# A change to a kernel

A Trainium2 kernel in raw Bass. Each change is traced through the code before it is run; then its result is given, and at the end why.

## The inputs

From the reference program:

~~~python
D_MODEL = 1024
BATCH = 1
SEQ = 256
DEPTH = 1
DEC_BATCH = 8
DEC_SEQ = 1
PAST_LEN = 256
PAGE_SIZE = 128
H_A = 4
DK_A = 128
DV_A = 128
W_A = H_A * DV_A
HGRN_CHUNK = 64
H_B = 4
DK_B = 64
DV_B = 2 * DK_B
QK_B = H_B * 2 * DK_B
W_B = H_B * DV_B
Q_BLOCK = 128
NEG_INF = -1e30
N_EXPERTS = 32
TOP_K = 4
D_FF = D_MODEL
SWIGLU_LIMIT = 7.0
SWIGLU_ALPHA = 1.702
MOE_BLOCK = 128
EPS = 1e-6
IN_SPLITS = (W_A, 2 * W_A, 3 * W_A, 4 * W_A, 4 * W_A + QK_B, 4 * W_A + 2 * QK_B,
             4 * W_A + 2 * QK_B + W_B, 4 * W_A + 2 * QK_B + W_B + D_MODEL)
D_IN = 4 * W_A + 2 * QK_B + W_B + 2 * D_MODEL
kernel_name = 'hgrn2_diffattn_moe_decoder_step'
~~~

The reference program's inputs, by name, type and shape:

~~~text
x_prompt: float32 [1, 256, 1024]
x_sample: float32 [8, 1, 1024]
cache_k: float32 [1, 20, 128, 4, 128]
cache_v: float32 [1, 20, 128, 4, 128]
state_hgrn: float32 [1, 8, 4, 128, 128]
page_table: int32 [8, 2]
c_prompt: float32 [1, 1024]
c_sample: float32 [8, 1024]
w_mod: float32 [1, 1024, 6144]
b_mod: float32 [1, 6144]
g_pre_mix: float32 [1, 1024]
g_post_mix: float32 [1, 1024]
g_pre_ffn: float32 [1, 1024]
g_post_ffn: float32 [1, 1024]
w_in: float32 [1, 1024, 5632]
hgrn_lb: float32 [2, 512]
g_hgrn: float32 [1, 4, 128]
lam_q1: float32 [1, 64]
lam_k1: float32 [1, 64]
lam_q2: float32 [1, 64]
lam_k2: float32 [1, 64]
g_subln: float32 [1, 128]
w_proj_a: float32 [1, 512, 1024]
w_proj_b: float32 [1, 512, 1024]
w_out: float32 [1, 1024, 1024]
w_router: float32 [1, 1024, 32]
b_router: float32 [1, 32]
w_gate_up: float32 [1, 32, 1024, 2048]
b_gate_up: float32 [1, 32, 2048]
w_down: float32 [1, 32, 1024, 1024]
b_down: float32 [1, 32, 1024]
~~~

## The kernel

This version passes the check below. Parts that the changes do not touch are left out, as marked.

~~~python
import math
from contextlib import ExitStack
import numpy as np
import concourse.bass as bass
from concourse import mybir
F32 = mybir.dt.float32
BF16 = mybir.dt.bfloat16
I32 = mybir.dt.int32
U32 = mybir.dt.uint32
ALU = mybir.AluOpType
ACT = mybir.ActivationFunctionType
AX = mybir.AxisListType.X
P = 128
D = 1024
KC = D // P
TP = 256
NS = 8
T = TP + NS
NCH = 3
# ... lines 20 to 22 left out
CHUNK = 64
NHC = TP // CHUNK
# ... lines 25 to 27 left out
E = 32
TOPK = 4
M = 32
MAXB = E + T * TOPK // M + 1
# ... lines 32 to 99 left out
AUX_ORDER = ["vt"] + [f"xt{k}" for k in range(KC)] + ["mt0"] + """
# ... lines 101 to 105 left out
CHUNKS = [2, 0, 1]
AUX = {n: i for i, n in enumerate(AUX_ORDER)}
# ... lines 108 to 110 left out
def build(nc, a, o):
    ctx = ExitStack()
    with ctx:
# ... lines 114 to 116 left out
        def S(name):
            if name not in sems:
                sems[name] = ctx.enter_context(nc.semaphore(name))
            return sems[name]
        big = sb("big", [P, (NSLOT - 1) * UNIT])
# ... lines 122 to 150 left out
        biases = sb("biases", [96, 2 * D], BF16)
        sel = sb("sel", [96, E], BF16)
        zeros = sb("zeros", [96, P], BF16)
# ... lines 154 to 158 left out
        tab = sb("tab", [1, E + 1], I32)
# ... lines 160 to 164 left out
        PB = [ctx.enter_context(nc.psum_tensor(f"PB{i}", [P, 512], F32)) for i in range(8)]
        def C(name, rows=P):
            at, w = CONST[name]
            return cst[0:rows, at:at + w]
        ident = C("ident")
        def late_tile(i, n=H * T):
            return late[:, i * H * T:i * H * T + n]
        AQ, FG, LN, GC, KK, KD, ET, OA, OB = (
# ... lines 173 to 193 left out
        xn = wide[:, :].rearrange("p (c d) -> p c d", c=NCH)
# ... lines 195 to 236 left out
        def sv(n, lo=0, hi=None, rows=P, r0=0):
            s, w = sm[n]
            return small[r0:rows, s + lo:s + (w if hi is None else hi)]
        mo = {}
# ... lines 241 to 254 left out
        mask = cst[:, dead + 896:dead + 992].rearrange("p (c e) -> p c e", c=NCH)
# ... lines 256 to 260 left out
        mo["Pg"] = cst[:, dead + 512:dead + 608]
        square = modf[:, 0:D]
        ysq = modf[:, 0:512]
        ffn_scale = [(0, D, gates[:, 0:D])]
        ffn_shift = [(0, 512, tok[:, :]), (512, D, gpost[:, :])]
        ffn_scale_s = [(0, 768, attf[0:NS, :]), (768, D, C("sbias", NS)[:, 0:256])]
        ffn_shift_s = [(0, 512, modf[0:NS, 1024:1536]), (512, D, gpre[0:NS, :])]
        x1r = big[:, 3 * UNIT:3 * UNIT + NCH * D].rearrange("p (c d) -> p c d", c=NCH)
        g2r = big[:, 4 * UNIT:4 * UNIT + 2 * D].rearrange("p (s d) -> p s d", s=2)
        outr = big[:, 5 * UNIT:5 * UNIT + NCH * D].rearrange("p (c d) -> p c d", c=NCH)
        acc_of = {(0, 0): PB[0], (0, 1): PB[1], (1, 0): PB[2], (1, 1): PB[3]}
        GU = PB[4]
        DN, MISC, ACC2 = (PB[5 + ((AUX["pos"] + 1) + i) % 3] for i in range(3))
        def acc(c, half):
            return acc_of[c, half][:, :]
# ... lines 276 to 283 left out
        def aux(name):
            return PB[5 + (AUX[name] + 1) % 3]
        rows_of = [P, P, NS]
# ... lines 287 to 300 left out
        def _(sp):
            wmod = a["w_mod"][0].rearrange("(k p) n -> p k n", p=P)
            win = a["w_in"][0].rearrange("(k p) n -> p k n", p=P)
            def load_pa():
                w = a["w_proj_a"][0].rearrange("(h p) n -> p h n", p=P)
                sp.wait_ge(S("self_ready"), 1)
                sp.wait_ge(S("pd_ready"), H)
                sp.dma_start(pa_tile[0], w[:, :, 0:512]).then_inc(S("pa0_landed"), 16)
                sp.wait_ge(S("ms_ready"), 1)
                sp.dma_start(pa_tile[1], w[:, :, 512:1024]).then_inc(S("pa1_landed"), 16)
            for dst, src in ((vrows[VC:VC + 8, :], a["c_prompt"].rearrange("a (k p) -> (a k) p", p=P)),
                             (vrows[VC + 8:VC + 72, :], a["c_sample"].rearrange("a (k p) -> (a k) p", p=P)),
                             (ident, a["consts"][:, 0:P])):
                sp.dma_start(dst, src).then_inc(S("small_loaded"), 16)
            sp.dma_start(x[:, 0:2, :], a["x_prompt"][0].rearrange("(c p) d -> p c d", p=P)).then_inc(S("x_loaded"), 16)
            for n, u in enumerate(UNITS):
                if n >= 4:
                    sem, value = after_unit(n - 4)
                    sp.wait_ge(S(sem), value)
# ... lines 320 to 334 left out
                sp.dma_start(dst, src).then_inc(S(f"piece{n % 4}_landed"), 16)
            def load_unit(n):
# ... lines 337 to 341 left out
                sp.dma_start(unit_slot(n), src).then_inc(unit_landed(n)[0], 16)
            sp.wait_ge(S("merge_full"), 2 * KC)
            sp.wait_ge(S("st_stored"), 16)
            for h in range(2):
                sp.wait_ge(S(f"s0_{h}_stored"), 32)
            for n in range(4):
                load_unit(n)
            sp.wait_ge(S("merge_free"), 2 * KC)
            load_unit(7)
            sp.wait_ge(S("out_stored"), 32)
            load_unit(8)
            sp.wait_ge(S("yo_full"), 4)
            for n in (4, 5):
                load_unit(n)
            sp.wait_ge(S("x_spilled"), 48)
            sp.wait_ge(S("h2_ready"), NCH)
            sp.wait_ge(S("aux_full"), AUX["xb1"] + 1)
            load_unit(6)
            sp.wait_ge(S("aux_full"), AUX["rt1"] + 1)
            load_unit(9)
            sp.wait_ge(S("tab_ready"), 1)
            for n in range(NSLOT, NLOAD):
                e, u = (n - NSLOT) // NU, (n - NSLOT) % NU
                if n == NSLOT or u == 0:
                    before = sp.value_load(used_tab[0:1, e:e + 1], min_val=0, max_val=NU * MAXB)
                sp.wait_ge(S("w_used"), before + (u + 1))
                load_unit(n)
            before = sp.value_load(used_tab[0:1, E - 2:E - 1], min_val=0, max_val=NU * MAXB)
            sp.wait_ge(S("w_used"), before + NU)
            sp.dma_start(x1r[:, 0:2, :], x_spill[0:TP, :].rearrange("(c p) d -> p c d", p=P)).then_inc(S("x1_back"), 16)
            sp.dma_start(g2r[:, 0, :], bass.AP(g_rows.tensor, 9 * D, [[0, P], [1, D]])).then_inc(S("g2_loaded"), 16)
            for j in range(4):
                cols = slice(j * 256, (j + 1) * 256)
                sp.dma_start(x1r[32 * j:32 * j + NS, 2, 0:256], x_spill[TP:T, cols]).then_inc(S("x1_back"), 16)
                sp.dma_start(g2r[32 * j:32 * j + NS, 1, 0:256], g_rows[1, 1:9, cols]).then_inc(S("g2_loaded"), 16)
            for j in range(2):
                sp.wait_ge(S("final_ready"), 2)
                sp.dma_start(o[1][:, 0, j * 256:(j + 1) * 256], outr[32 * j:32 * j + NS, 2, 0:256]
                             ).then_inc(S("samples_stored"), 16)
            sp.wait_ge(S("samples_stored"), 64)
        @block.gpsimd
        def _(pool):
# ... lines 384 to 442 left out
            for which, (g, first) in enumerate(((1, 0), (2, 2), (1, 2), (2, 0))):
                for i in range(2):
                    j = first + i
# ... lines 446 to 452 left out
            pool.memset(xn[:, 2, :], 0.0).then_inc(S("zeroed"), 1)
            for which, parts in ((3, ffn_scale_s), (2, ffn_shift_s)):
                for lo, hi, dst in parts:
                    pool.dma_start(dst, g_rows[which, 1:9, lo:hi]).then_inc(S("ffn_loaded"), 16)
            for lo, hi, dst in ffn_shift:
                pool.dma_start(dst, bass.AP(g_rows.tensor, 2 * 9 * D + lo, [[0, P], [1, hi - lo]])
                               ).then_inc(S("ffn_loaded"), 16)
            pool.wait_ge(S("merge_free"), 2 * KC)
# ... lines 461 to 477 stand in the diff
                    pool.dma_start(b_down[half][32 * j:32 * j + 32, :], a["b_down"][0, :, half * 512:(half + 1) * 512]
                                   ).then_inc(S("bdown_loaded"), 16)
            pool.wait_ge(S("x1_back"), 80)
            pool.wait_ge(S("scaled"), 1)
            pool.tensor_tensor(outr[:, 0, :], outr[:, 0, :], x1r[:, 0, :], ALU.add).then_inc(S("first_ready"), 1)
        @block.tensor
        def _(pe):
            def begin(name):
                if AUX[name] >= 3:
                    pe.wait_ge(S("aux_free"), AUX[name] - 2)
                return aux(name)
            def full(mm):
                mm.then_inc(S("aux_full"), 1)
# ... lines 491 to 494 left out
            def tr(out, in_, n=P):
                return pe.transpose(out, in_, ident[0:n, 0:n])
            pe.wait_ge(S("small_loaded"), 16 * 8)
            full(tr(begin("vt")[:, 0:NV], vrows[0:NV, :], NV))
# ... lines 499 to 510 left out
            def mods_after(u, half):
                for _ in range(MODS_AFTER[2 * IN_ORDER.index(u) + half]):
                    mod_part(*mods.pop(0))
            def mod_cols(name, g):
# ... lines 515 to 518 left out
                full(mm)
# ... lines 520 to 539 left out
            def in_tok(u, *between):
                names = IN_NAMES[u]
                banks = [proj_bank(n) for n in names]
                for half in range(2):
                    w = unit("in", u, half)
                    for c in range(2):
                        for k in range(KC):
                            mm = pe.matmul(banks[c][:, half * 256:(half + 1) * 256], hT[:, k, c * P:(c + 1) * P],
                                           w[:, k * 256:(k + 1) * 256], start=(k == 0), stop=(k == KC - 1))
                        if half:
                            mm.then_inc(S("proj_full"), 1)
                        for step in between[3 * half + c]:
                            step[0](*step[1:])
                    for k in range(KC):
                        j = k % 4
                        mm = pe.matmul(banks[2][32 * j:32 * j + 32, half * 256:(half + 1) * 256], hT[:, k, T - 32:T],
                                       w[:, k * 256:(k + 1) * 256], start=(k < 4), stop=(k >= 4))
                    mm.then_inc(S("proj_full" if half else "tok_half"), 1)
                    mods_after(u, half)
                    for step in between[3 * half + 2]:
                        step[0](*step[1:])
            def x_T(k):
                bank = begin(f"xt{k}")
                pe.wait_ge(S("xn_ready"), 1)
                for c in range(NCH):
                    n = rows_of[c]
                    mm = tr(bank[:, c * P:c * P + n], xn[0:n, c, k * P:(k + 1) * P], n)
                full(mm)
# ... lines 568 to 610 left out
            def value_rows(name):
                bank = begin(name)
                pe.wait_ge(S("cst_loaded"), 16)
# ... lines 614 to 621 left out
            def outer(h):
                for b in range(2):
                    bank = begin(f"ou{h}{b}")
                    pe.wait_ge(S("aux_free"), AUX["kks"] + 1)
# ... lines 626 to 648 left out
            def out_b(h):
                bank = begin(f"ob{h}")
                pe.wait_ge(S("aux_free"), AUX[f"pt{h}"] + 1)
# ... lines 652 to 656 left out
            def sample_scores():
                bank = begin("ss")
                pe.wait_ge(S("cst_loaded"), 16)
# ... lines 660 to 680 left out
            def sample_outputs():
                bank = begin("sv")
                pe.wait_ge(S("vals_ready"), 1)
# ... lines 684 to 686 left out
                full(mm)
            def state_outputs():
                bank = begin("so")
                pe.wait_ge(S("vals_ready"), 2)
                for h in range(H):
                    mm = pe.matmul(bank[:, h * NS:(h + 1) * NS], vals[:, h * P:(h + 1) * P],
                                   C("onehot_e")[:, 0:NS], start=True, stop=True)
                full(mm)
            def head_sums(branch, sq):
                for i in range(3):
                    bank = begin(f"n{branch}{i}")
                    pe.wait_ge(S(f"sq{branch}_ready"), 1)
                    full(pe.matmul(bank[:, 0:352], C("ones"), sq[:, i * 352:(i + 1) * 352], start=True, stop=True))
            def logit_consts():
                bank = begin("lc")
                pe.wait_ge(S("wr_loaded"), 32)
                pe.wait_ge(S("aux_free"), AUX["mt1"] + 1)
# ... lines 704 to 708 left out
                full(mm)
# ... lines 710 to 736 left out
            def branch(name, src, first):
                for s in range(KC):
                    if first + s == 2:
# ... lines 740 to 745 left out
                    i = first + s
# ... lines 747 to 772 left out
            def x1_T(c, first, *names):
                n = rows_of[c]
                for i, name in enumerate(names):
                    bank = begin(name)
                    pe.wait_ge(S("x1_half"), first + (2 if c == 2 else i + 1))
                    for q in range(KC // len(names)):
# ... lines 779 to 788 stand in the diff
                        pe.wait_ge(S("x1T0_copied"), k // 4 + 1)
                    else:
                        pe.wait_ge(S("x1T1_ready" if k < 4 else "x1T1_copied"), 1)
                    mm = pe.matmul(bank[0:n, 0:E], hT[:, k, c * P:c * P + n], (wr if c == 2 else wrA)[:, k, :],
                                   start=(k == 0), stop=(k == KC - 1))
                full(mm)
            out_rows(0, 0).then_inc(S("yo_full"), 1)
            pe.wait_ge(S("yt_ready"), 2)
            for i in range(2):
                full(pe.matmul(begin(f"ys{i}")[0:NS, :], C("selt"), ytile[:, i * 512:(i + 1) * 512],
                               start=True, stop=True))
            out_rows(0, 1).then_inc(S("yo_full"), 1)
            x1_T(2, 0, "xs")
            out_rows(1, 0).then_inc(S("yo_full"), 1)
            x1_T(0, 2, "xa0", "xa1")
# ... lines 804 to 823 stand in the diff
                for c in range(2):
                    for half in range(2):
                        for j in range(4):
                            rows = slice(32 * j, 32 * j + 32)
                            pe.matmul(acc(c, half)[rows, :], gate_T[rows, c * E:(c + 1) * E], b_down[half][rows, :],
# ... lines 829 to 835 left out
            def gather():
                for c in range(NCH):
                    for j in range(4):
                        by_row = xn[:, c, :].rearrange("t (u g i r) -> t g u r i", u=4, g=4, r=2)[:, j]
                        mm = pe.matmul(MISC[32 * j:32 * j + 32, 0:256], mo["Pm"][:, c * M:(c + 1) * M],
                                       by_row, start=(c == 0), stop=(c == NCH - 1))
                mm.then_inc(S("gathered"), 1)
            def scatter_prompt(last, chunks=(0, 1)):
                for c in chunks:
                    for half in range(2):
                        mm = pe.matmul(acc(c, half), mo["PgT"][64 * half:64 * half + 64, c * P:(c + 1) * P],
                                       mo["y"][64 * half:64 * half + 64, :], start=False, stop=last,
                                       tile_position=(64 * half, 0))
                return mm
            def scatter_samples(last):
                for j in range(4):
                    rows = slice(64 * (j // 2), 64 * (j // 2) + 64)
                    mm = pe.matmul(ACC2[32 * j:32 * j + NS, 0:256], mo["PgT"][rows, TP:T],
                                   mo["y"][rows, (j % 2) * 256:(j % 2 + 1) * 256], start=False, stop=last,
                                   tile_position=(64 * (j // 2), 32 * j))
                mm.then_inc(S("scattered"), 1)
            def gates_T():
                for c in range(NCH):
                    n = rows_of[c]
                    for j in range(4):
# ... lines 861 to 877 stand in the diff
                first = pe.value_load(tab[0:1, e:e + 1], min_val=0, max_val=MAXB)
                last = pe.value_load(tab[0:1, e + 1:e + 2], min_val=1, max_val=MAXB)
                with pe.Fori(first, last) as b:
                    pe.wait_ge(S("xT_ready"), b + 1)
                    pe.wait_ge(S("pgT_ready"), b + 1)
                    for j in range(4):
                        pe.matmul(GU[32 * j:32 * j + 32, :], sel[:, e:e + 1].to_broadcast([96, M]), groups(biases[:, :])[:, j // 2, j % 2],
                                  start=True, stop=False)
                    for u in range(4):
                        pe.wait_ge(*unit_landed(e * NU + u))
                        w = unit_slot(e * NU + u)
                        for r in range(2):
                            for j in range(4):
                                mm = pe.matmul(GU[32 * j:32 * j + 32, :], mo["xT"][:, (2 * u + r) * M:(2 * u + r + 1) * M],
# ... lines 892 to 904 left out
                    for u in range(2):
                        pe.wait_ge(*unit_landed(e * NU + 4 + u))
                        w = unit_slot(e * NU + 4 + u)
                        for r in range(4):
                            for half in range(2):
                                j = 2 * half + r % 2
                                mm = pe.matmul(DN[32 * j:32 * j + 32, :], mo["actT"][:, (4 * u + r) * M:(4 * u + r + 1) * M],
                                               w[:, r * D + half * 512:r * D + (half + 1) * 512],
                                               start=(u == 0 and r < 2), stop=(u == 1 and r >= 2))
                        mm.then_inc(S("w_used"), 1)
            nblocks = pe.value_load(tab[0:1, E:E + 1], min_val=1, max_val=MAXB)
            pe.wait_ge(S("y_ready"), nblocks + 1)
            pe.wait_ge(S("pgT_ready"), nblocks + 1)
# ... lines 918 to 921 left out
            for j in range(4):
                mm = pe.matmul(GU[32 * j:32 * j + 32, 0:1], C("onehot_e"), sv("y2", 4, 5), start=True, stop=True)
            mm.then_inc(S("samples_summed"), 1)
        @block.scalar
        def _(act):
            chain = {}
            def do(ins, sem="act_link"):
                chain[sem] = chain.get(sem, 0) + 1
                ins.then_inc(S(sem), 1)
                act.wait_ge(S(sem), chain[sem])
# ... lines 932 to 942 left out
            for c in range(NCH):
                n = rows_of[c]
                do(act.activation(hTf[0:n, 0:D], x[0:n, c, :], ACT.Square,
                                  accum_out=sv("ssq", c, c + 1, n)))
            do(act.activation(sv("rs"), sv("ssq"), ACT.Sqrt, scale=1.0 / D, bias=eps[:, :]), "rms_ready")
            act.wait_ge(S("vt_ready"), 2)
            do(act.activation(sv("lb", 4, 12), sv("lb", 4, 12), ACT.Exp), "lbe_ready")
            for k in range(KC):
                act.wait_ge(S("aux_full"), AUX[f"xt{k}"] + 1)
                act.wait_ge(S("aux_free"), AUX[f"xt{k}"])
                do(act.activation(hT[:, k, :], aux(f"xt{k}")[:, 0:T], ACT.Copy))
                act.nop().then_inc(S("aux_free"), 1)
# ... lines 955 to 958 left out
            def take(dst, name, j, func=ACT.Copy, **kw):
# ... lines 960 to 967 left out
            def take_rows(name, dst):
                for c in range(2):
                    do(act.activation(dst[:, c, :], bank(f"{name}{c}")[:, :], ACT.Copy), "proj_free")
                if name == "va":
                    act.wait_ge(S("aux_full"), AUX["vbT"] + 1)
                do(act.activation(tok[:, :], bank(f"{name}s")[:, :], ACT.Copy), "proj_free")
            for j in range(H):
                take(QT, "bq", j, scale=0.125)
                if j == 0:
                    act.dma_start(cst[:, P:], a["consts"][:, P:]).then_inc(S("cst_loaded"), 16)
# ... lines 978 to 1008 left out
            do(act.activation(KDf, GCf, ACT.Exp, scale=-1.0), "eg_ready")
# ... lines 1010 to 1019 left out
            act.wait_ge(S("aux_free"), AUX["ob3"] + 1)
            for j in range(KC):
                take(gaT, "ga", j, ACT.Sigmoid)
            for j in range(KC):
# ... lines 1024 to 1026 left out
                if j == 5:
                    act.wait_ge(S("ms_ready"), 1)
                    do(act.activation(GCf, GCf, ACT.Ln, bias=eps[:, :]))
                    do(act.activation(GCf, GCf, ACT.Exp, scale=-0.5), "hrms_ready")
# ... lines 1031 to 1033 left out
            act.wait_ge(S("aux_free"), AUX["na0"])
            for i in range(3):
                act.wait_ge(S("aux_full"), AUX[f"na{i}"] + 1)
                do(act.activation(LNf[:, i * 352:(i + 1) * 352], aux(f"na{i}")[:, 0:352], ACT.Ln, scale=1.0 / DV,
                                  bias=eps[:, :]))
                act.nop().then_inc(S("aux_free"), 1)
            do(act.activation(LNf, LNf, ACT.Exp, scale=-0.5), "hrms_ready")
            def y_square(c, i):
                n = rows_of[c]
                if c == 2:
                    act.wait_ge(S("aux_full"), AUX[f"ys{i}"] + 1)
# ... lines 1045 to 1048 left out
                do(act.activation(ysq[0:n, :], src[0:n, :], ACT.Square,
                                  accum_out=sv("y2", 2 * c + i, 2 * c + i + 1, n)), "squares_ready")
            def x1T_copy(c, i, name):
                act.wait_ge(S("aux_full"), AUX[name] + 1)
                do(act.activation(hT[:, 4 * i:4 * i + 4, c * P:(c + 1) * P],
                                  aux(name)[:, :].rearrange("p (k t) -> p k t", k=4), ACT.Copy), f"x1T{c}_copied")
                act.nop().then_inc(S("aux_free"), 1)
            act.wait_ge(S("rows_stored"), 144)
            for step, c in enumerate(CHUNKS):
                n = rows_of[c]
                y_square(c, 0)
                if c == 1:
                    act.wait_ge(S("aux_free"), AUX["xa0"])
                    for i in range(2):
                        x1T_copy(0, i, f"xa{i}")
                y_square(c, 1)
                act.wait_ge(S("squares_summed"), 2 * step + 1)
                do(act.activation(sv("rs", c, c + 1, n), sv("rs", c, c + 1, n), ACT.Sqrt, scale=1.0 / D,
                                  bias=eps[0:n, :]), "roots_ready")
                for i in range(2):
                    act.wait_ge(S("x1_half"), 2 * step + i + 1)
# ... lines 1070 to 1081 stand in the diff
                do(act.activation(sv("ge", 4 * c, 4 * c + 4, n), sv("top", 8 * c, 8 * c + 4, n), ACT.Exp,
                                  bias=sv("gr", c, c + 1, n), accum_out=sv("gs", c, c + 1, n)), "ge_ready")
            act.wait_ge(S("tab_ready"), 1)
            nblocks = act.value_load(tab[0:1, E:E + 1], min_val=1, max_val=MAXB)
            with act.Fori(0, nblocks) as b:
                act.wait_ge(S("w_used"), b * NU + 4)
                act.activation(mo["sig"], GU[0:64, :], ACT.Sigmoid, scale=ALPHA).then_inc(S("sig_ready"), 1)
                act.wait_ge(S("gates_turned"), b + 2)
                act.activation(mo["PgT"], GU[:, 0:T], ACT.Copy).then_inc(S("pgT_ready"), 1)
                act.wait_ge(S("w_used"), b * NU + NU)
                act.activation(mo["y"], DN[:, :], ACT.Copy).then_inc(S("y_ready"), 1)
# ... lines 1093 to 1096 left out
            for c in range(2):
                for half in range(2):
                    do(act.activation(outr[:, c, half * 512:(half + 1) * 512], acc(c, half), ACT.Square,
                                      accum_out=sv("y2", 2 * c + half, 2 * c + half + 1)), "m2_ready")
                act.wait_ge(S("m2_summed"), c + 1)
                do(act.activation(sv("rs", c, c + 1), sv("ssq", c, c + 1), ACT.Sqrt, scale=1.0 / D,
                                  bias=eps[:, :]), "mrms_ready")
            act.wait_ge(S("samples_summed"), 1)
            do(act.activation(sv("rs", 2, 3), GU[:, 0:1], ACT.Sqrt, scale=1.0 / D, bias=eps[:, :]), "mrms_ready")
# ... lines 1106 to 1120 left out
        def _(dve):
            chain = {}
            def do(ins, sem="dve_link"):
                chain[sem] = chain.get(sem, 0) + 1
                ins.then_inc(S(sem), 1)
                dve.wait_ge(S(sem), chain[sem])
            def bank(name):
                dve.wait_ge(S("aux_full"), AUX[name] + 1)
# ... lines 1129 to 1134 left out
            def stt(out, x0, s, x1, op0, op1, sem="dve_link"):
                do(dve.scalar_tensor_tensor(out, x0, s, x1, op0, op1), sem)
# ... lines 1137 to 1143 left out
            dve.nop().then_inc(S("aux_free"), 1)
            dve.nop().then_inc(S("vt_ready"), 1)
# ... lines 1146 to 1149 left out
            dve.nop().then_inc(S("vt_ready"), 1)
# ... lines 1151 to 1155 left out
            for c in range(NCH):
                n = rows_of[c]
                ts(xn[0:n, c, :], x[0:n, c, :], sv("rs", c, c + 1, n), None, ALU.mult)
            dve.nop().then_inc(S("xn_ready"), 1)
            def mod_rows(g):
# ... lines 1161 to 1170 left out
                else:
                    tt(mod[64:128, g, :], mod[64:128, g, :], gpost[64:128, :], ALU.mult)
                    stt(mod[0:64, g, :], mod[0:64, g, :], 1.0, gpre[:, :], ALU.add, ALU.mult)
                dve.nop().then_inc(S("mod_free"), 1)
# ... lines 1175 to 1183 left out
            def free():
                dve.nop().then_inc(S("aux_free"), 1)
            mod_rows(0)
            b = bank("mt0")
            dve.wait_ge(S("aux_free"), AUX["mt0"])
# ... lines 1189 to 1204 left out
            dve.nop().then_inc(S("lam_dots"), 1)
# ... lines 1206 to 1214 left out
            def rows_out(name, dst, ready=None):
                copy(dst, bank(name)[0:dst.shape[0], 0:dst.shape[1]])
                free()
                if ready:
                    dve.nop().then_inc(S(ready), 1)
            def query(b):
# ... lines 1221 to 1225 left out
                dve.nop().then_inc(S("k_used"), 1)
            def biased(h, m):
# ... lines 1228 to 1235 left out
                dve.nop().then_inc(S("s_ready"), 1)
            def difference(h):
# ... lines 1238 to 1245 left out
                dve.nop().then_inc(S("pd_ready"), 1)
# ... lines 1247 to 1266 left out
            dve.wait_ge(S("cst_loaded"), 16)
# ... lines 1268 to 1286 left out
            dve.nop().then_inc(S("f_ready"), 1)
# ... lines 1288 to 1293 left out
            dve.nop().then_inc(S("gc_ready"), 1)
            probs(1)
            for h in range(H):
                last = GC[:, h, CHUNK - 1:TP:CHUNK].unsqueeze(2).to_broadcast([P, NHC, CHUNK])
                tt(LN[:, h, 0:TP].rearrange("p (c t) -> p c t", c=NHC), last,
                   GC[:, h, 0:TP].rearrange("p (c t) -> p c t", c=NHC), ALU.subtract)
            dve.nop().then_inc(S("gd_ready"), 1)
# ... lines 1301 to 1304 left out
            dve.nop().then_inc(S("hg_qk"), 1)
# ... lines 1306 to 1311 left out
            dve.nop().then_inc(S("self_ready"), 1)
# ... lines 1313 to 1316 left out
            dve.nop().then_inc(S("ss_ready"), 1)
            dve.wait_ge(S("egl_ready"), 1)
            tt(LN[:, :, 0:TP], LN[:, :, 0:TP], KK[:, :, 0:TP], ALU.mult)
            dve.nop().then_inc(S("hg_k2"), 1)
# ... lines 1321 to 1330 left out
            dve.nop().then_inc(S("pair_ready"), 1)
# ... lines 1332 to 1357 left out
            def sample_state(h):
# ... lines 1359 to 1366 left out
                dve.nop().then_inc(S("s0_ready"), 1)
            def head_sum(branch, msf):
# ... lines 1369 to 1372 left out
                dve.nop().then_inc(S("ms_ready"), 1)
            def head_norm(branch, OT, ms, msf):
# ... lines 1375 to 1377 left out
                else:
                    for h in range(H):
                        stt(OT[:, h, :], OT[:, h, :], sv("gsl"), ms[:, h, :], ALU.mult, ALU.mult)
                dve.nop().then_inc(S("oF_ready"), 1)
# ... lines 1382 to 1391 left out
            dve.nop().then_inc(S("state_ready"), 1)
# ... lines 1393 to 1398 left out
            copy(vals, PB[4][:, :], "vals_ready")
# ... lines 1400 to 1407 left out
            dve.nop().then_inc(S("ob_ready"), 1)
# ... lines 1409 to 1420 left out
            copy(vals, PB[4][:, :], "vals_ready")
# ... lines 1422 to 1424 left out
            dve.nop().then_inc(S("oa_ready"), 1)
# ... lines 1426 to 1433 left out
            for h in range(H):
                stt(OA[:, h, :], OA[:, h, :], VT[:, VGA + h:VGA + h + 1], agT[:, h, :], ALU.mult, ALU.mult)
# ... lines 1436 to 1447 left out
            def y_gain(c, i):
                n = rows_of[c]
                dve.wait_ge(S("squares_ready"), 4 * CHUNKS.index(c) + i + 1)
# ... lines 1451 to 1453 left out
                tt(xn[0:n, c, cols], src[0:n, :], G[0:n, c // 2, cols], ALU.mult)
                if c == 2:
                    free()
            def residual(c):
                n = rows_of[c]
                tt(sv("rs", c, c + 1, n), sv("y2", 2 * c, 2 * c + 1, n), sv("y2", 2 * c + 1, 2 * c + 2, n), ALU.add,
                   "squares_summed")
                dve.wait_ge(S("roots_ready"), 2 * CHUNKS.index(c) + 1)
                do(dve.reciprocal(sv("rs", c, c + 1, n), sv("rs", c, c + 1, n)))
                for i in range(2):
                    cols = slice(i * 512, (i + 1) * 512)
# ... lines 1465 to 1477 stand in the diff
                for lo, hi, row in ffn_scale_s if c == 2 else ffn_scale:
                    stt(xn[0:n, c, lo:hi], x[0:n, c, lo:hi], sv("rs2", c, c + 1, n), row, ALU.mult, ALU.mult)
                for lo, hi, row in ffn_shift_s if c == 2 else ffn_shift:
                    tt(xn[0:n, c, lo:hi], xn[0:n, c, lo:hi], row, ALU.add)
                dve.nop().then_inc(S("h2_ready"), 1)
            def read_logits(c):
                n = rows_of[c]
                at = E if c == 2 else 0
                stt(lg[0:n, c, :], bank(f"rt{c}")[0:n, 0:E], sv("rs2", c, c + 1, n), sv("lcon", at, at + E, n),
# ... lines 1487 to 1503 stand in the diff
            residual(2)
            do(dve.memset(cst[:, dead + 512:dead + 1088], 0.0))
            do(dve.memset(zeros[:, :], 0.0), "zeros_ready")
            scale2(2)
            h2_rows(2)
# ... lines 1509 to 1511 left out
            tt(hT[:, :, TP:T], bank("xs")[:, 0:KC * NS].rearrange("p (k b) -> p k b", k=KC), A2[:, :, 1:9], ALU.mult)
            dve.nop().then_inc(S("xsT_ready"), 1)
            free()
            scale2(0)
            h2_rows(0)
# ... lines 1517 to 1530 stand in the diff
            eq3 = mo["eq"].rearrange("p (g m) -> p g m", m=M)
            g3 = sv("grel").unsqueeze(2).to_broadcast([P, NCH * TOPK, M])
            ge3 = sv("ge").unsqueeze(2).to_broadcast([P, NCH * TOPK, M])
            eq_sum = mo["eq"].rearrange("p (c k m) -> p c m k", c=NCH, k=TOPK)
            P3 = mo["Pm"].rearrange("p (c m) -> p c m", c=NCH)
            eqG3 = mo["eqG"].rearrange("p (g m) -> p g m", m=M)
            eqG_sum = mo["eqG"].rearrange("p (c k m) -> p c m k", c=NCH, k=TOPK)
            Pg3 = mo["Pg"].rearrange("p (c m) -> p c m", c=NCH)
            pos = bank("pos")[:, 0:NCH * E].rearrange("p (c e) -> p c e", c=NCH)
            stt(sv("first"), pos[:, :, 0], 1.0, mask[:, :, 0], ALU.add, ALU.mult)
            do(dve.scalar_tensor_tensor(P3, C("iota_slot").unsqueeze(1).to_broadcast([P, NCH, M]), 1.0,
                                        sv("first").unsqueeze(2).to_broadcast([P, NCH, M]), ALU.add, ALU.is_equal), "P_ready")
            over = mo["eq"][:, 0:9 * E].rearrange("p (e s) -> p e s", e=E)
            dve.wait_ge(S("totals_full"), 1)
            tt(over, GU[:, 0:E].unsqueeze(2).to_broadcast([P, E, 9]),
# ... lines 1546 to 1559 stand in the diff
            free()
            tt(picked, onehot, place.unsqueeze(2).to_broadcast([P, NCH, TOPK, E]), ALU.mult)
            do(dve.tensor_reduce(sv("g", 0, 2 * TOPK), picked[:, 0:2, :, :].rearrange("p c k e -> p (c k) e"), AX, ALU.add))
            do(dve.tensor_reduce(sv("g", 2 * TOPK, 3 * TOPK, NS), picked[0:NS, 2, :, :], AX, ALU.add))
            copy(sv("grel"), sv("g"))
            do(dve.tensor_tensor(eq3, iota, g3, ALU.is_equal))
            for step, c in enumerate(CHUNKS):
                n = rows_of[c]
# ... lines 1568 to 1570 left out
                pick = picked[:, c, :, :]
                tt(pick[0:n], onehot[0:n, c, :, :], sv("ge", 4 * c, 4 * c + 4, n).unsqueeze(2).to_broadcast([n, TOPK, E]), ALU.mult)
                do(dve.tensor_reduce(lg[0:n, c, :], pick[0:n].rearrange("p k e -> p e k"), AX, ALU.add))
            do(dve.transpose(gate_T, lg.rearrange("p c e -> p (c e)")), "gate_T_ready")
            nblocks = dve.value_load(tab[0:1, E:E + 1], min_val=1, max_val=MAXB)
            with dve.Fori(0, nblocks) as b:
# ... lines 1577 to 1587 left out
                dve.tensor_scalar(mo["lin"], GU[64:128, :], 1.0 + LIMIT, 1.0 - LIMIT, ALU.min, ALU.max
# ... lines 1589 to 1591 left out
                dve.scalar_tensor_tensor(mo["lin"], GU[0:64, :], LIMIT, mo["lin"], ALU.min, ALU.mult
                                         ).then_inc(S("gu_free"), 1)
                dve.wait_ge(S("gu_free"), b + 1)
                for h in range(2):
                    cols = slice(h * 256, (h + 1) * 256)
                    mm = dve.scalar_tensor_tensor(act_rows[64 * h:64 * h + 64, :], mo["sig"][:, cols], SIG_MAX,
                                                  mo["lin"][:, cols], ALU.min, ALU.mult)
                mm.then_inc(S("act_ready"), 1)
                dve.wait_ge(S("act_ready"), b + 1)
                dve.transpose(mo["actT"].rearrange("p (k m) -> p k m", m=M),
                              act_rows.rearrange("p (u i r) -> p u r i", u=2, r=4)).then_inc(S("actT_ready"), 1)
                dve.wait_ge(S("gathered"), b + 2)
                dve.transpose(mo["xT"], MISC[:, 0:256]).then_inc(S("xT_ready"), 1)
            dve.wait_ge(S("x1_back"), 80)
            dve.wait_ge(S("g2_loaded"), 80)
            for c in range(2):
# ... lines 1608 to 1612 left out
                for half in range(2):
                    cols = slice(half * 512, (half + 1) * 512)
                    stt(outr[:, c, cols], acc(c, half), sv("rs", c, c + 1), g2r[:, 0, cols], ALU.mult, ALU.mult)
                if c == 0:
                    dve.nop().then_inc(S("scaled"), 1)
                else:
                    tt(outr[:, c, :], outr[:, c, :], x1r[:, c, :], ALU.add)
                    dve.nop().then_inc(S("final_ready"), 1)
            dve.wait_ge(S("mrms_ready"), 3)
            do(dve.reciprocal(sv("rs", 2, 3), sv("rs", 2, 3)))
            stt(outr[:, 2, 0:256], ACC2[:, 0:256], sv("rs", 2, 3), g2r[:, 1, 0:256], ALU.mult, ALU.mult)
            tt(outr[:, 2, 0:256], outr[:, 2, 0:256], x1r[:, 2, 0:256], ALU.add)
            dve.nop().then_inc(S("final_ready"), 1)
# ... lines 1626 to 1645 left out
~~~

## The check

Each version is built for the chip and then run in the instruction-level simulator with its race detector on. The run must end, and the outputs must be finite and agree with the reference within bounds. A version can fail by a data race, a semaphore race, a deadlock, NaN or inf, wrong values, a read of memory that it has not written, or a refusal by the build. The simulator fills memory that was never written with NaN and refuses most reads of bytes that still belong to an earlier tile. The race detector takes semaphore waits and drains, with what follows from them, as order. Queue order serves between TensorE's matmuls and transposes, except in the row-tile case below; on another engine it does not order a compute instruction's write after an earlier compute instruction's read, whatever the distance. It also counts as data races, when nothing orders them, two engines on one PSUM bank and 32-partition quadrant, reads included; two matmuls from different row tiles of one tiling mode into one bank and quadrant; and two Pool instructions in which different Q7 cores both read or both write the same 16 partitions, the cores being counted from each operand's start partition. A wait on an engine's compute instruction covers its earlier compute instructions. Most reads of SBUF or PSUM bytes last written under another tensor's name are refused, padding included.

## Change 1, to the kernel above

~~~diff
--- before.py
+++ after.py
@@ -461,17 +461,18 @@
             for lo, hi, dst in ffn_scale:
                 pool.dma_start(dst, bass.AP(g_rows.tensor, 3 * 9 * D + lo, [[0, P], [1, hi - lo]])
                                ).then_inc(S("ffn_loaded"), 16)
+            pool.wait_ge(S("cst_loaded"), 16)
+            pool.tensor_copy(sel[:, :], C("onehot_e", 96)).then_inc(S("sel_ready"), 1)
             pool.wait_ge(S("x1_ready"), 1)
             pool.dma_start(x_spill[TP:T, :], x[0:NS, 2, :]).then_inc(S("x_spilled"), 16)
             for c in range(2):
                 pool.wait_ge(S("x1_ready"), c + 2)
                 pool.dma_start(x_spill[c * P:(c + 1) * P, :], x[:, c, :]).then_inc(S("x_spilled"), 16)
-            pool.wait_ge(S("cst_loaded"), 16)
-            pool.tensor_copy(sel[:, :], C("onehot_e", 96)).then_inc(S("sel_ready"), 1)
-            pool.wait_ge(S("h2_ready"), NCH)
+            pool.tensor_tensor(xn[:, 1, :], x[:, 1, :], ffn_scale[0][2], ALU.mult).then_inc(S("h2_ready"), 1)
+            pool.wait_ge(S("h2_ready"), NCH + 1)
             for lo, hi, row in ffn_shift:
                 pool.tensor_tensor(xn[:, 1, lo:hi], xn[:, 1, lo:hi], row, ALU.add).then_inc(S("h2_ready"), 1)
-            pool.wait_ge(S("h2_ready"), NCH + 2)
+            pool.wait_ge(S("h2_ready"), NCH + 3)
             pool.wait_ge(S("roots_ready"), 2 * NCH)
             for j in range(4):
                 for half in range(2):
@@ -779,10 +780,17 @@
                         k = 4 * i + q
                         mm = tr(bank[:, q * n:(q + 1) * n], x[0:n, c, k * P:(k + 1) * P], n)
                     full(mm)
+            def keep_busy(bank, n):
+                for _ in range(n):
+                    pe.matmul(bank[:, 2 * P:3 * P], ident, C("ones"), start=True, stop=True)
+            def zero(bank, n):
+                pe.matmul(bank[:, 0:n], zeros[:, :], biases[:, 0:n], start=True, stop=False)
             def logits(c):
                 n = rows_of[c]
                 bank = begin(f"rt{c}")
                 for k in range(KC):
+                    if c == 1 and k == 4:
+                        keep_busy(GU, 3)
                     if c == 2:
                         pe.wait_ge(S("xsT_ready"), 1)
                     elif c == 0:
@@ -804,20 +812,32 @@
             logits(2)
             out_rows(1, 1).then_inc(S("yo_full"), 1)
             logits(0)
+            pe.wait_ge(S("vals_ready"), 2)
+            pe.wait_ge(S("zeros_ready"), 1)
+            for half in range(2):
+                zero(acc(0, half), 512)
+            keep_busy(GU, 8)
             x1_T(1, 4, "xb0", "xb1")
             logits(1)
             bank = begin("pos")
-            for c, blocks in ((2, (2,)), (0, (2, 0)), (1, (2, 0, 1))):
-                for b in blocks:
-                    pe.wait_ge(S("mask_ready"), CHUNKS.index(b) + 1)
-                    mm = pe.matmul(bank[:, c * E:(c + 1) * E], C("tri") if b == c else C("ones"), mask[:, b, :],
-                                   start=(b == blocks[0]), stop=(b == blocks[-1]))
-            full(mm)
-            for b in CHUNKS:
-                mm = pe.matmul(GU[:, 0:E], C("ones"), mask[:, b, :], start=(b == 2), stop=(b == 1))
-            mm.then_inc(S("totals_full"), 1)
-            def zero(bank, n):
-                pe.matmul(bank[:, 0:n], zeros[:, :], biases[:, 0:n], start=True, stop=False)
+            def places(c, b, first, last):
+                return pe.matmul(bank[:, c * E:(c + 1) * E], C("tri") if b == c else C("ones"), mask[:, b, :],
+                                 start=first, stop=last)
+            def totals(b):
+                return pe.matmul(GU[:, 0:E], C("ones"), mask[:, b, :], start=(b == 2), stop=(b == 1))
+            pe.wait_ge(S("mask_ready"), 1)
+            places(2, 2, True, True)
+            places(0, 2, True, False)
+            totals(2)
+            pe.wait_ge(S("mask_ready"), 2)
+            places(0, 0, False, True)
+            places(1, 2, True, False)
+            places(1, 0, False, False)
+            totals(0)
+            keep_busy(MISC, 6)
+            pe.wait_ge(S("mask_ready"), 3)
+            full(places(1, 1, False, True))
+            totals(1).then_inc(S("totals_full"), 1)
             def down_biases():
                 pe.wait_ge(S("bdown_loaded"), 16 * 8)
                 pe.wait_ge(S("gate_T_ready"), 1)
@@ -861,17 +881,16 @@
                         mm = pe.matmul(GU[32 * j:32 * j + 32, c * P:c * P + n], mo["Pg"][0:n, c * M:(c + 1) * M],
                                        ident[0:n, 0:n], start=True, stop=True, tile_position=(0, 32 * j))
                 mm.then_inc(S("gates_turned"), 1)
-            pe.wait_ge(S("zeros_ready"), 1)
-            pe.wait_ge(S("sel_ready"), 1)
-            for c in range(2):
-                for half in range(2):
-                    zero(acc(c, half), 512)
             pe.wait_ge(S("P_ready"), 1)
-            pe.wait_ge(S("h2_ready"), NCH + 2)
+            pe.wait_ge(S("h2_ready"), NCH + 3)
             gather()
+            for half in range(2):
+                zero(acc(1, half), 512)
             pe.wait_ge(S("aux_free"), AUX["rt1"] + 1)
             zero(ACC2, 256)
+            pe.wait_ge(S("sel_ready"), 1)
             pe.wait_ge(S("tab_ready"), 1)
+            keep_busy(GU, 4)
             for e in range(E):
                 if e == 2:
                     down_biases()
@@ -1070,12 +1089,15 @@
                     cols = slice(i * 512, (i + 1) * 512)
                     do(act.activation(square[0:n, cols], x[0:n, c, cols], ACT.Square,
                                       accum_out=sv("s2", 2 * c + i, 2 * c + i + 1, n)), "squares_ready")
+                if c == 1:
+                    act.wait_ge(S("aux_free"), AUX["xb1"])
+                    x1T_copy(1, 1, "xb1")
                 act.wait_ge(S("squares_summed"), 2 * step + 2)
                 do(act.activation(sv("rs2", c, c + 1, n), sv("rs2", c, c + 1, n), ACT.Sqrt, scale=1.0 / D,
                                   bias=eps[0:n, :]), "roots_ready")
-                if c == 1:
-                    act.wait_ge(S("aux_free"), AUX["xb1"])
-                    x1T_copy(1, 1, "xb1")
+            act.wait_ge(S("h2_ready"), NCH)
+            act.wait_ge(S("root_ready"), 1)
+            do(act.activation(xn[:, 1, :], xn[:, 1, :], ACT.Copy, scale=sv("rs2", 1, 2)), "h2_ready")
             for step, c in enumerate(CHUNKS):
                 n = rows_of[c]
                 act.wait_ge(S("top_ready"), step + 1)
@@ -1465,13 +1487,18 @@
                     stt(x[0:n, c, cols], xn[0:n, c, cols], sv("rs", c, c + 1, n), x[0:n, c, cols], ALU.mult, ALU.add,
                         "x1_half")
                 dve.nop().then_inc(S("x1_ready"), 1)
-            def scale2(c):
+            def sum2(c):
                 n = rows_of[c]
                 dve.wait_ge(S("squares_ready"), 4 * CHUNKS.index(c) + 4)
                 tt(sv("rs2", c, c + 1, n), sv("s2", 2 * c, 2 * c + 1, n), sv("s2", 2 * c + 1, 2 * c + 2, n), ALU.add,
                    "squares_summed")
+            def root2(c):
+                n = rows_of[c]
                 dve.wait_ge(S("roots_ready"), 2 * CHUNKS.index(c) + 2)
                 do(dve.reciprocal(sv("rs2", c, c + 1, n), sv("rs2", c, c + 1, n)))
+            def scale2(c):
+                sum2(c)
+                root2(c)
             def h2_rows(c):
                 n = rows_of[c]
                 dve.wait_ge(S("ffn_loaded"), 16 * 7)
@@ -1487,17 +1514,22 @@
                     ALU.mult, ALU.add)
                 dve.wait_ge(S("aux_free"), AUX[f"rt{c}"])
                 free()
-            def route(c):
+            def pick(c):
                 n = rows_of[c]
                 do(dve.max(sv("top", 8 * c, 8 * c + 8, n), lg[0:n, c, :]))
                 ts(sv("gr", c, c + 1, n), sv("top", 8 * c, 8 * c + 1, n), -1.0, None, ALU.mult)
                 dve.nop().then_inc(S("top_ready"), 1)
                 do(dve.max_index(sv("idx", 8 * c, 8 * c + 8, n).bitcast(U32), sv("top", 8 * c, 8 * c + 8, n), lg[0:n, c, :]))
                 copy(sv("idf", 8 * c, 8 * c + 8, n), sv("idx", 8 * c, 8 * c + 8, n).bitcast(U32))
+            def masked(c):
+                n = rows_of[c]
                 tt(onehot[0:n, c, :, :], C("iota_e", n).unsqueeze(1).to_broadcast([n, TOPK, E]),
                    sv("idf", 8 * c, 8 * c + 4, n).unsqueeze(2).to_broadcast([n, TOPK, E]), ALU.is_equal)
                 do(dve.tensor_reduce(mask[0:n, c, :], onehot[0:n, c, :, :].rearrange("p k e -> p e k"), AX, ALU.add),
                    "mask_ready")
+            def route(c):
+                pick(c)
+                masked(c)
             dve.wait_ge(S("zeroed"), 2)
             y_gain(2, 0)
             y_gain(2, 1)
@@ -1517,14 +1549,18 @@
             y_gain(1, 0)
             read_logits(2)
             route(2)
+            do(dve.memset(mo["PgT"], 0.0), "pgT_ready")
+            do(dve.memset(tab[0:1, :], 0))
             y_gain(1, 1)
             residual(1)
             read_logits(0)
             copy(hT[:, 0:4, P:2 * P], bank("xb0")[:, :].rearrange("p (k t) -> p k t", k=4), "x1T1_ready")
             free()
-            route(0)
-            scale2(1)
-            stt(xn[:, 1, :], x[:, 1, :], sv("rs2", 1, 2), ffn_scale[0][2], ALU.mult, ALU.mult, "h2_ready")
+            sum2(1)
+            pick(0)
+            root2(1)
+            dve.nop().then_inc(S("root_ready"), 1)
+            masked(0)
             read_logits(1)
             route(1)
             iota = C("iota_slot").unsqueeze(1).to_broadcast([P, NCH * TOPK, M])
@@ -1546,14 +1582,12 @@
                C("steps").unsqueeze(1).to_broadcast([P, E, 9]), ALU.is_gt)
             do(dve.tensor_reduce(sv("nb"), over, AX, ALU.add))
             do(dve.tensor_tensor_scan(sv("incl"), C("ones")[:, 0:E], sv("nb"), 0.0, ALU.mult, ALU.add))
-            do(dve.memset(tab[0:1, :], 0))
             copy(tab[0:1, 1:E + 1], sv("incl", rows=1))
             ts(used_tab[0:1, :], sv("incl", rows=1), -1.0, float(NU), ALU.add, ALU.mult)
             dve.nop().then_inc(S("tab_ready"), 1)
             dve.wait_ge(S("gathered"), 1)
             dve.transpose(mo["xT"], MISC[:, 0:256]).then_inc(S("xT_ready"), 1)
             do(dve.memset(mo["y"], 0.0), "y_ready")
-            do(dve.memset(mo["PgT"], 0.0), "pgT_ready")
             dve.nop().then_inc(S("gates_turned"), 1)
             tt(sv("cmp"), sv("incl"), sv("nb"), ALU.subtract)
             stt(place, sv("cmp").unsqueeze(1).to_broadcast([P, NCH, E]), float(M), pos, ALU.mult, ALU.add)
~~~

### Trace

1. The hunks in diff order.
- Pool tail: `sel` copy moved up; Pool now multiplies `xn[:,1,:] = x[:,1,:]*gates` (`h2_ready` +1). Waits become NCH+1 and NCH+3.
- PE helpers: `keep_busy` (columns 256:384 of a bank), `zero` defined earlier, three dummies on GU inside `logits(1)`.
- PE after `logits(0)`: waits `vals_ready` 2 and `zeros_ready`, zeroes PB[0] and PB[1], eight dummies on GU; `places`/`totals` interleaved, six dummies on MISC.
- PE before the expert loop: old zero block gone; PB[2], PB[3] zeroed after `gather()`; `sel_ready` wait later; four dummies on GU.
- ACT: `x1T_copy(1, 1, "xb1")` ahead of the second root; new in-place scaling of `xn[:,1,:]` (`h2_ready` +1).
- DVE: `scale2` and `route` split; chunk 1's multiply removed; `root_ready` added; `PgT` and `tab` memsets earlier.

2. Count of `h2_ready`. DVE gives 2 (`h2_rows(2)`, `h2_rows(0)`), the Pool multiply is the third, ACT the fourth, the two Pool adds the fifth and sixth. Pool waits 4 before its adds, and 6 = NCH+3 before going on; PE waits 6 before `gather()`. ACT waits 3 first, so its increment cannot precede the multiply's. ACT's `do(..., "h2_ready")` then waits for 1, already met; ACT touches `xn` no more in the printed lines. The counts agree.

3. Are the Pool multiply's inputs ready? `gates` comes from a DMA that Pool itself issued, and issue is not completion. Pool has waited `x1_ready` 3, which DVE gives after `residual(1)`. Before that DVE ran `h2_rows(2)` with `dve.wait_ge(S("ffn_loaded"), 16 * 7)`; the DMAs number 2+2+2+1 = 7. The landing is therefore carried to Pool. `xn[:,1,:]` was last read in `residual(1)`, whose `stt` goes through `do`. Both operands and the output are SBUF fp32, legal for Pool. Pool then ACT then Pool on `xn[:,1,:]` is ordered by counts 3, 4, and ACT's scalar by `root_ready`, given after `root2(1)` completes through `do`.

4. What else waited on the third `h2_ready`? SP:
`sp.wait_ge(S("x_spilled"), 48)`, `sp.wait_ge(S("h2_ready"), NCH)`, `sp.wait_ge(S("aux_full"), AUX["xb1"] + 1)`, `load_unit(6)`.
These name three readers of `x`: the spill DMAs, the multiply by the FFN scale, and the last transposes. The slot's address is left out, but an SBUF load that waits for all spills of `x` marks slot 6 as lying on `x`.

5. Which reader of `x` is not named? ACT, in its third step (c = 1): `act.activation(square[0:n, cols], x[0:n, c, cols], ACT.Square, ...)`, after `x1_half` 5 and 6, giving `squares_ready` 11 and 12. Before the change the third `h2_ready` came from DVE after `scale2(1)`, with `dve.wait_ge(S("squares_ready"), 4 * CHUNKS.index(c) + 4)` = 12. So SP's wait then covered ACT's squares.

6. Is that still carried some other way? Each of SP's waits from `merge_free` on:
- `x_spilled` 48: the last spill follows `x1_ready` 3, given by DVE in `residual(1)`. The latest ACT result `residual(1)` takes is `roots_ready` 5, the first root of step 2, before the squares of `x` in that step.
- `h2_ready` 3: the Pool multiply, behind the same `x1_ready` 3 and behind DMA issue. No ACT wait.
- `aux_full` at xb1: PE's `x1_T(1, 4, ...)` waits `x1_half` 5 and 6 (DVE, `residual(1)`) and `begin`'s `aux_free` AUX["xb1"]-2, which frees entries up to xb1-3. In PE's issue order that is rt2, freed by DVE in `read_logits(2)`, before `residual(1)`. The exact list is left out, but the ACT free after the squares is that of xb1 itself, which cannot be below its own index minus 2.
- `yo_full` 4, `out_stored`, `merge_free`: earlier.
The new ACT `h2_ready` (fourth) follows the squares, but SP asks for three only. No edge runs from `squares_ready` 11 or 12 to SP's load.

7. Could the wait meet the fourth increment instead? The value 3 suffices, so SP is released by the multiply. ACT's read of `x[:,1,512:1024]` and the DMA write of unit 6 are unordered. In time the square may well finish first, as Pool's multiply is slow, but the check counts order from waits, not time.

8. PSUM places, briefly. GU: last printed earlier reader is the DVE copy behind `vals_ready` 2, which PE waits for. `totals` accumulate in GU with starts at b = 2; the dummies in between go to MISC, so the group's bits survive. MISC is the bank of entry pos-2; if that is xb1, its reader is ACT, and `logits(1)` at k ≥ 4 waits `x1T1_copied`. The four GU dummies before the loop follow `tab_ready`, after DVE's read in `over`. These close.

9. Early zero of PB[0], PB[1]: if they hold chunk 0's `out_rows`, DVE's reads precede `x1_half` and ACT's precede `x1T0_copied`, both waited for by then. The bank choice inside `out_rows` is left out. `zero` also reads `biases`, whose writer is left out; `sel_ready` no longer stands before this read, and `zeros_ready`, given by DVE's memset of `zeros`, covers DVE's earlier compute but, of Pool's work, only what precedes `zeroed`. This remains undecided.

10. Early memsets: `tab` is its own tensor and the copy to `tab[0:1, 1:E + 1]` follows on DVE through `do`. The address of `PgT` is left out. No cycle appears: ACT's early xb1 copy needs `aux_free` of xb0, which DVE gives before `sum2(1)`; DVE's `root2(1)` then waits for ACT.

11. Weighing. The certain loss is the order between ACT's squares of `x` chunk 1 and SP's `load_unit(6)`: the third `h2_ready` moved to an instruction that does not wait for those squares. It rests on slot 6 covering `x`, which SP's waits imply. The forecast is a data race in SBUF; an unguarded `biases` read is only possible.

Verdict before the run: it fails with a data race (chance of passing: 23 in 100).

### Result

The version failed with a data race.

~~~text
RaceCondition: Single-core race (core 0)
WRITE(big) without proper synchronization with prior op READ(big) which is Activation instruction #119, but this WRITE is only synchronized with Activation instructions through #118. The current op is SDMA packets on HWDGE queue of SP (qSPDynamicHW) engines 0,1,2,3,4,5,6,7,8,9,10,11,12,13,14,15 (#66 on engine 0).
Prior Instruction I-7554 : ACT Activation wait:S[x1_half]>=5 out=[dt.float32@mod_set:[[1536, 128], [1, 512]], dt.float32@small_set+448:[[672, 128], [1, 1]]] in=[dt.float32@big_set+25600:[[36864, 128], [1, 512]], 0, 1, 0] func=ActivationFunctionType.Square  update:S[squares_ready]++1
Current Instruction I-179 :  SP DMACopy wait:S[aux_full]>=76 out=[dt.float32@big_set+24576:[[36864, 128], [1, 4096]]] in=[dt.float32@in_w_gate_up_set+2097152:[[4096, 128], [1, 4096]]] queue=qSPDynamicHW mode=Copy oob_is_err=True cce_op=AluOpType.bypass single_packet=False ant_dge_precooked=True  update:S[w6_landed]+=16
~~~

## Trying a fix

Steps 5 and 6 found this. READ is ACT's square for `c == 1`, `i == 0` (`x1_half` 5); WRITE is SP's `load_unit(6)` after `aux_full` 76. ACT #119 gives a `squares_ready` count that SP's `h2_ready` 3 does not carry. The fourth `h2_ready`, ACT's own, carries it.

~~~diff
--- before.py
+++ after.py
@@ -355,5 +355,5 @@
                 load_unit(n)
             sp.wait_ge(S("x_spilled"), 48)
-            sp.wait_ge(S("h2_ready"), NCH)
+            sp.wait_ge(S("h2_ready"), NCH + 1)
             sp.wait_ge(S("aux_full"), AUX["xb1"] + 1)
             load_unit(6)
~~~

The fourth increment comes from ACT after both squares and after its wait for the Pool multiply, so both readers of `x` precede the load. Pool's two later increments follow its wait for 4, so the count is unambiguous. ACT's scaling needs nothing from unit 6, so no cycle appears. The risk is a hidden second fault: the early `PgT` memset or the zeroing of PB[2] and PB[3], whose surroundings are partly left out. Chance of passing: 84 in 100.

The patched version passed the check.

The run confirms the patched wait is enough for the check; that version was not run on a chip. The patch cures the fault with more order than needed: the squares end before ACT's second root, DVE's `root2(1)` and ACT's scaling of `xn`, yet unit 6 now waits for all of these. It gives up that overlap and keeps the change otherwise. `load_unit(9)` follows the same SP wait; no other printed place needs mending.

## Why change 1 failed

The rule is the check's: semaphore waits, with what follows from them, are order. Before the change the third `h2_ready` came from DVE after `scale2(1)`, whose wait for all the squares protected the load. The Trainium skill's architecture page says engines run in parallel and that unsynchronised access to the same memory is a real hazard. A chip is therefore exposed; whether timing would hide it is not run.

The trace in hindsight. Steps 4 to 6 decided it, and they hold. Recounted: squares 11 and 12, `roots_ready` 5, 4*CHUNKS.index(1)+4 = 12, and 2+2+2+1 = 7 FFN DMAs. Step 7 names the second half of the chunk; the message names the first, and steps 5 and 6 covered both.

Slot 6 covering `x` was inferred in step 4 from waits because the layout is left out; the offsets in the message confirm it. Step 9's open doubt about `biases`, and the `out_rows` banks, rested on left-out lines; the patched version keeps the early zeroing, so the check accepts it. The same holds for step 10's early `PgT` memset.

To carry over. When an instruction that raises a semaphore moves to another engine or is split, list each waiter on that count and check every access that the old instruction's place in its queue and the waits before it carried, such as the last readers of a buffer that a DMA load then overwrites.
